# Top-k selection stage: per-half chunk order, score scheduling, and the threshold search

A Trainium2 kernel in raw Bass, reviewed for correctness before it was run.

## The reference

~~~python
import math
import jax, jax.numpy as jnp
from jax import lax
import numpy as np
D_MODEL = 1024
BATCH = 1
SEQ = 2048
DEPTH = 1
DEC_BATCH = 8
DEC_SEQ = 1
PAST_LEN = 512
PAGE_SIZE = 128
D_MIX = D_MODEL
C_CONV = D_MIX // 2
N_HEADS = 8
HEAD_DIM = (D_MIX - C_CONV) // N_HEADS
N_KV_HEADS = 2
GROUP = N_HEADS // N_KV_HEADS
CONV_W = 31
N_IDX_HEADS = 4
IDX_DIM = 64
TOPK_MAX = 256
N_META = 16
NUM_BUCKETS = 32
MAX_DISTANCE = 128
Q_BLOCK = 128
EPS = 1e-6
LN_EPS = 1e-5
PROJ_SIZES = (C_CONV, C_CONV, C_CONV,
              N_HEADS * HEAD_DIM, N_KV_HEADS * HEAD_DIM,
              N_KV_HEADS * HEAD_DIM, N_HEADS * HEAD_DIM,
              N_IDX_HEADS * IDX_DIM, IDX_DIM, N_IDX_HEADS)
PROJ_SPLITS = tuple(int(s) for s in np.cumsum(PROJ_SIZES)[:-1])
D_IN = int(sum(PROJ_SIZES))
kernel_name = "hymba_conformer_dsa_decode_step"
def rmsnorm(x, g):
    xf = x.astype(jnp.float32)
    y = xf * lax.rsqrt(jnp.mean(xf * xf, axis=-1, keepdims=True) + EPS) * g.astype(jnp.float32)
    return y.astype(x.dtype)
def project(xn, w_in):
    B, T = xn.shape[:2]
    h = xn @ w_in
    ua, ub, gc, q, k, v, ga, iq, ik, iw = jnp.split(h, PROJ_SPLITS, axis=-1)
    u = ua * jax.nn.sigmoid(ub)
    q = q.reshape(B, T, N_HEADS, HEAD_DIM)
    k = k.reshape(B, T, N_KV_HEADS, HEAD_DIM)
    v = v.reshape(B, T, N_KV_HEADS, HEAD_DIM)
    iq = iq.reshape(B, T, N_IDX_HEADS, IDX_DIM) * (IDX_DIM ** -0.5)
    iw = iw * (N_IDX_HEADS ** -0.5)
    return u, gc, q, k, v, ga, iq, ik, iw
def conv_branch(u_ext, w, b, ln_g, ln_b):
    y = lax.conv_general_dilated(u_ext, w[:, None, :], window_strides=(1,), padding='VALID',
                                 dimension_numbers=('NWC', 'WIO', 'NWC'),
                                 feature_group_count=C_CONV) + b
    yf = y.astype(jnp.float32)
    mu = jnp.mean(yf, axis=-1, keepdims=True)
    var = jnp.mean(jnp.square(yf - mu), axis=-1, keepdims=True)
    yn = (yf - mu) * lax.rsqrt(var + LN_EPS) * ln_g.astype(jnp.float32) + ln_b.astype(jnp.float32)
    return jax.nn.silu(yn).astype(u_ext.dtype)
def t5_bucket(rel):
    n = jnp.maximum(rel, 0)
    max_exact = NUM_BUCKETS // 2
    large = max_exact + (jnp.log(jnp.maximum(n, 1).astype(jnp.float32) / max_exact)
                         / math.log(MAX_DISTANCE / max_exact)
                         * (NUM_BUCKETS - max_exact)).astype(jnp.int32)
    large = jnp.minimum(large, NUM_BUCKETS - 1)
    return jnp.where(n < max_exact, n, large)
def sparse_attend(q, iq, iw, qpos, k_all, v_all, ik_all, rel_bias, topk):
    B, T = q.shape[:2]
    L = k_all.shape[1]
    kpos = jnp.arange(L, dtype=jnp.int32)
    s = jnp.einsum('bthd,bsd->bths', iq.astype(jnp.float32), ik_all.astype(jnp.float32))
    score = jnp.einsum('bth,bths->bts', iw.astype(jnp.float32), jax.nn.relu(s))
    admissible = kpos[None, :] <= qpos[:, None]
    score = jnp.where(admissible[None], score, -jnp.inf)
    _, idx = lax.top_k(score, topk)
    valid = idx <= qpos[None, :, None]
    gather = jax.vmap(lambda a, i: a[i])
    k_sel = gather(k_all, idx)
    v_sel = gather(v_all, idx)
    qg = q.reshape(B, T, N_KV_HEADS, GROUP, HEAD_DIM)
    logits = jnp.einsum('btngd,btknd->btngk', qg, k_sel).astype(jnp.float32) * (HEAD_DIM ** -0.5)
    bias = rel_bias[t5_bucket(qpos[None, :, None] - idx)]
    bias = jnp.moveaxis(bias.reshape(B, T, topk, N_KV_HEADS, GROUP), 2, -1)
    logits = logits + bias.astype(jnp.float32)
    logits = jnp.where(valid[:, :, None, None, :], logits, -jnp.inf)
    p = jax.nn.softmax(logits, axis=-1)
    o = jnp.einsum('btngk,btknd->btngd', p.astype(v_sel.dtype), v_sel)
    return o.reshape(B, T, N_HEADS * HEAD_DIM)
def to_blocks(a, l_pad, n_blk):
    B, L = a.shape[:2]
    a = jnp.pad(a, ((0, 0), (0, l_pad - L)) + ((0, 0),) * (a.ndim - 2))
    return jnp.moveaxis(a.reshape((B, n_blk, Q_BLOCK) + a.shape[2:]), 1, 0)
def merge(conv_y, gc, attn_o, ga, w_out):
    mix = jnp.concatenate([conv_y * jax.nn.silu(gc), attn_o * jax.nn.silu(ga)], axis=-1)
    return mix @ w_out
def setup_inputs(seed: int = 0) -> dict:
    key = jax.random.key(seed)
    ks = jax.random.split(key, 17)
    n_pages = PAST_LEN // PAGE_SIZE
    n_pool = (DEC_BATCH * n_pages * 5) // 4
    nrm = jax.random.normal
    page_table = jax.random.permutation(ks[6], n_pool)[:DEC_BATCH * n_pages].reshape(DEC_BATCH, n_pages).astype(jnp.int32)
    return {
        "x_prompt": nrm(ks[0], (BATCH, SEQ, D_MODEL), jnp.float32),
        "x_sample": nrm(ks[1], (DEC_BATCH, DEC_SEQ, D_MODEL), jnp.float32),
        "cache_k": nrm(ks[2], (DEPTH, n_pool, PAGE_SIZE, N_KV_HEADS, HEAD_DIM), jnp.float32),
        "cache_v": nrm(ks[3], (DEPTH, n_pool, PAGE_SIZE, N_KV_HEADS, HEAD_DIM), jnp.float32),
        "cache_idx_k": nrm(ks[4], (DEPTH, n_pool, PAGE_SIZE, IDX_DIM), jnp.float32),
        "state_conv": 0.5 * nrm(ks[5], (DEPTH, DEC_BATCH, CONV_W - 1, C_CONV), jnp.float32),
        "page_table": page_table,
        "meta_tokens": nrm(ks[7], (N_META, D_MODEL), jnp.float32),
        "rel_bias": 0.5 * nrm(ks[8], (NUM_BUCKETS, N_HEADS), jnp.float32),
        "norm_g": 1.0 + 0.05 * nrm(ks[9], (DEPTH, D_MODEL), jnp.float32),
        "w_in": nrm(ks[10], (DEPTH, D_MODEL, D_IN), jnp.float32) * D_MODEL ** -0.5,
        "conv_w": nrm(ks[11], (DEPTH, CONV_W, C_CONV), jnp.float32) * CONV_W ** -0.5,
        "conv_b": 0.02 * nrm(ks[12], (DEPTH, C_CONV), jnp.float32),
        "conv_ln_g": 1.0 + 0.05 * nrm(ks[13], (DEPTH, C_CONV), jnp.float32),
        "conv_ln_b": 0.02 * nrm(ks[14], (DEPTH, C_CONV), jnp.float32),
        "w_out": nrm(ks[15], (DEPTH, D_MIX, D_MODEL), jnp.float32) * D_MIX ** -0.5,
        "final_norm_g": 1.0 + 0.05 * nrm(ks[16], (D_MODEL,), jnp.float32),
    }
def reference(x_prompt, x_sample, cache_k, cache_v, cache_idx_k, state_conv, page_table,
              meta_tokens, rel_bias, norm_g, w_in, conv_w, conv_b, conv_ln_g, conv_ln_b,
              w_out, final_norm_g):
    B, S, _ = x_prompt.shape
    L_p = S + N_META
    topk_p = min(TOPK_MAX, L_p // 4)
    n_blk = -(-L_p // Q_BLOCK)
    L_pad = n_blk * Q_BLOCK
    pos_blocks = jnp.arange(L_pad, dtype=jnp.int32).reshape(n_blk, Q_BLOCK)
    DB, T_s, _ = x_sample.shape
    n_pages = page_table.shape[1]
    past = n_pages * cache_k.shape[2]
    L_s = past + T_s
    topk_s = min(TOPK_MAX, L_s // 4)
    pos_s = past + jnp.arange(T_s, dtype=jnp.int32)
    xp = jnp.concatenate([jnp.broadcast_to(meta_tokens[None].astype(x_prompt.dtype), (B, N_META, D_MODEL)),
                          x_prompt], axis=1)
    xs = x_sample
    kp, vp, ikp, cp = [], [], [], []
    ksm, vsm, iks, cs = [], [], [], []
    for l in range(DEPTH):
        xn = rmsnorm(xp, norm_g[l])
        u, gc, q, k, v, ga, iq, ik, iw = project(xn, w_in[l])
        u_ext = jnp.pad(u, ((0, 0), (CONV_W - 1, 0), (0, 0)))
        cy = conv_branch(u_ext, conv_w[l], conv_b[l], conv_ln_g[l], conv_ln_b[l])
        o_blk = lax.map(lambda a: sparse_attend(a[0], a[1], a[2], a[3], k, v, ik, rel_bias, topk_p),
                        (to_blocks(q, L_pad, n_blk), to_blocks(iq, L_pad, n_blk),
                         to_blocks(iw, L_pad, n_blk), pos_blocks))
        o = jnp.moveaxis(o_blk, 0, 1).reshape(B, L_pad, N_HEADS * HEAD_DIM)[:, :L_p]
        xp = xp + merge(cy, gc, o, ga, w_out[l])
        kp.append(k); vp.append(v); ikp.append(ik); cp.append(u_ext[:, -(CONV_W - 1):])
        xn = rmsnorm(xs, norm_g[l])
        u, gc, q, k, v, ga, iq, ik, iw = project(xn, w_in[l])
        u_ext = jnp.concatenate([state_conv[l].astype(u.dtype), u], axis=1)
        cy = conv_branch(u_ext, conv_w[l], conv_b[l], conv_ln_g[l], conv_ln_b[l])
        k_past = cache_k[l][page_table].reshape(DB, past, N_KV_HEADS, HEAD_DIM)
        v_past = cache_v[l][page_table].reshape(DB, past, N_KV_HEADS, HEAD_DIM)
        ik_past = cache_idx_k[l][page_table].reshape(DB, past, IDX_DIM)
        k_all = jnp.concatenate([k_past.astype(k.dtype), k], axis=1)
        v_all = jnp.concatenate([v_past.astype(v.dtype), v], axis=1)
        ik_all = jnp.concatenate([ik_past.astype(ik.dtype), ik], axis=1)
        o = sparse_attend(q, iq, iw, pos_s, k_all, v_all, ik_all, rel_bias, topk_s)
        xs = xs + merge(cy, gc, o, ga, w_out[l])
        ksm.append(k); vsm.append(v); iks.append(ik); cs.append(u_ext[:, -(CONV_W - 1):])
    y_prompt = rmsnorm(xp, final_norm_g)[:, N_META:]
    y_sample = rmsnorm(xs, final_norm_g)
    return (y_prompt, y_sample,
            jnp.stack(kp), jnp.stack(vp), jnp.stack(ikp), jnp.stack(cp),
            jnp.stack(ksm), jnp.stack(vsm), jnp.stack(iks), jnp.stack(cs))
_drawn_inputs = setup_inputs
def setup_inputs(seed=0):
    import zlib
    import numpy as np
    out = dict(_drawn_inputs(seed))
    spreads = {}
    factors = {'rel_bias': 3.731, 'conv_b': 5.936, 'conv_ln_g': 3.434, 'conv_ln_b': 8.0}
    for name, (base, spread) in spreads.items():
        noise = np.random.default_rng([zlib.crc32(name.encode()), seed]).standard_normal(out[name].shape)
        drawn = base * np.exp(spread * noise) if base else spread * noise
        out[name] = __import__('jax').numpy.asarray(drawn.astype(out[name].dtype))
    for name, factor in factors.items():
        out[name] = (out[name] * factor).astype(out[name].dtype)
    return out
~~~

## The kernel before

This version passed the check below.

Parts that the change does not touch are left out, as marked.

~~~python
import concourse.bass as bass
from concourse import mybir
from contextlib import ExitStack
import math
import numpy as np
f32 = mybir.dt.float32
f32r = mybir.dt.float32r
bf16 = mybir.dt.bfloat16
i32 = mybir.dt.int32
ALU = mybir.AluOpType
ACT = mybir.ActivationFunctionType
AX = mybir.AxisListType
D = 1024
KC = D // 128
SEQ, META = 2048, 16
LP = SEQ + META
P = 128
NT = -(-LP // P)
LAST = NT - 1
LREM = LP - LAST * P
SROW, NS = 32, 8
C = 512
CC = C // 128
NH, HD, NKV, GRP = 8, 64, 2, 4
IH = 4
TAPS = 31
PAST, PAGE = 512, 128
NPAGE = PAST // PAGE
LS = PAST + 1
TOPK_P, TOPK_S = 256, 128
NBUCKET = 32
OFF = dict(ua=0, ub=512, gc=1024, q=1536, k=2048, v=2176, ga=2304, iq=2816, ik=3072, iw=3136)
NAT = 2 * 128 + 64 + IH
NEG = -1.0e30
EPS, LN_EPS = 1e-6, 1e-5
HALF = 8
SLOTS = NT - HALF
HALVES = ([[14, 15, 16], [11, 12, 13], [8, 9, 10]], [[5, 6, 7], [2, 3, 4], [0, 1]])
UNIT = 1024
# ... lines 40 to 49 left out
BANDX = 384
CONST_COLS = dict(ident=(0, 128), causal=(128, 128), e8=(256, 64), e4=(320, 32), iota=(352, 24), kk=(376, NT),
                  ones=(393, 128), e8t=(521, 8), band=(529, BANDX), samp=(529 + BANDX, LS))
NCONST = 529
def constants():
# ... lines 55 to 70 left out
    at("iota")[:] = np.tile(np.arange(8), 3)
# ... lines 72 to 84 left out
class Jobs:
    def __init__(self, jobs, slots=4):
        self.jobs, self.slots = jobs, slots
    def count(self, n, kinds):
        return sum(1 for j in self.jobs[:n] if j[0] in kinds)
def project_norm_and_keys(nc, t, mem):
# ... lines 91 to 98 left out
    J = Jobs(jobs)
    with ExitStack() as ctx:
        sb = lambda n, s, d=f32: ctx.enter_context(nc.sbuf_tensor(n, s, d))
        sem = lambda n: ctx.enter_context(nc.semaphore(n))
# ... lines 103 to 113 left out
        psum = ctx.enter_context(nc.psum_tensor("psum0", [128, 4, UNIT], f32))
# ... lines 115 to 132 left out
        def _(sp):
# ... lines 134 to 149 left out
            for i in range(NT):
                if i + 2 < NT:
                    load_x(i + 2)
                if i < HALF:
                    sp.wait_ge(dve_job, J.count(J.jobs.index(("xT", i)) + 1, ("xT", "ikT")))
                    sp.dma_start(t.d_xh[i], mem.xh[:, slot(i)].rearrange("p c t -> p (c t)").bitcast(f32)).then_inc(spill[i], 16)
                    sp.dma_start(t.d_xl[i], mem.xl[:, slot(i)].rearrange("p c t -> p (c t)").bitcast(f32)).then_inc(spill[i], 16)
# ... lines 157 to 172 left out
        def _(pool):
# ... lines 174 to 182 left out
            for i in range(NT):
# ... lines 184 to 186 left out
                pool.wait_ge(sq_done, i + 1)
                nc.gpsimd.tensor_scalar(ms[:, i:i + 1], ssq[:, i:i + 1], 1.0 / D, EPS, ALU.mult, ALU.add).then_inc(pool_step, 1)
                pool.wait_ge(pool_step, i + 2)
                nc.gpsimd.tensor_tensor(out=rstd[:, i:i + 1], in0=ms[:, i:i + 1], in1=mhalf[:, :], op=ALU.pow).then_inc(rstd_done, 1)
        @block.scalar
        def _(act):
# ... lines 193 to 200 left out
            for n, (kind, i) in enumerate(J.jobs):
                if kind == "xT" and i + 1 < NT:
                    square(i + 1)
                act.wait_ge(pe_job, n + 1)
                u = psum[:, n % 4]
                if kind == "xT":
# ... lines 207 to 220 left out
        def _(dve):
            def scale(i):
                dve.wait_ge(rstd_done, i + 1)
                if i >= 2:
                    dve.wait_ge(pe_job, J.jobs.index(("xT", i - 2)) + 1)
                nc.vector.tensor_scalar(xs[:, i % 2, :], xst[:, i % 2, :], rstd[:, i:i + 1], None, ALU.mult).then_inc(xs_done, 1)
            scale(0)
            for n, (kind, i) in enumerate(J.jobs):
# ... lines 229 to 241 left out
        def _(pe):
            ident = part(mem.cst, "ident")
            for n, (kind, i) in enumerate(J.jobs):
                u = psum[:, n % 4]
                if n >= 4:
                    pe.wait_ge(act_job, n - 3)
                    if J.count(n - 3, ("xT", "ikT")):
                        pe.wait_ge(dve_job, J.count(n - 3, ("xT", "ikT")))
                if kind == "xT":
                    if n == 0:
                        pe.wait_ge(c_in, 32)
                    pe.wait_ge(xs_done, i + 1)
                    for c in range(KC):
                        last = nc.tensor.transpose(u[:, c * P:(c + 1) * P], xs[:, i % 2, c * P:(c + 1) * P], ident)
                elif kind == "nat":
                    if i == 0:
                        pe.wait_ge(w_lo, 1)
                    pe.wait_ge(dve_job, J.count(J.jobs.index(("xT", i)) + 1, ("xT", "ikT")))
                    xh, xl = mem.xh[:, slot(i)], mem.xl[:, slot(i)]
                    for c in range(KC):
                        for k, (a, b) in enumerate(((xh, wnh), (xh, wnl), (xl, wnh))):
                            last = nc.tensor.matmul(u[:, 0:NAT], a[:, c, :], b[:, c, :], start=(c == 0 and k == 0),
                                                    stop=(c == KC - 1 and k == 2))
                else:
                    pe.wait_ge(nat_done, i + 1)
                    last = nc.tensor.transpose(u[:, 0:128], natst[:, i % 2, 256:384], ident)
                last.then_inc(pe_job, 1)
CHUNKS = [("iq", 0), ("iq", 1)] + [("q", j) for j in range(4)] + [(a, j) for j in range(4) for a in ("ub", "ua")] + \
         [(a, j) for a in ("gc", "ga") for j in range(4)]
SCORE_AT = {(0, 2): 0, (0, 10): 1, (0, 18): 2, (1, 8): 3, (1, 16): 4}
GROUPS = [[16, 15, 14], [13, 12, 11], [10, 9, 8], [7, 6, 5], [4, 3, 2]]
SEARCH = 6
def chunk_columns(name, j):
    if name in ("q", "ga"):
        return [(OFF[name] + 64 * j, 64), (OFF[name] + 256 + 64 * j, 64)]
    return [(OFF[name] + 128 * j, 128)]
def select_jobs():
    jobs = []
    for h, blocks in enumerate(HALVES):
        for c, (name, j) in enumerate(CHUNKS):
            if (h, c) in SCORE_AT:
                g = SCORE_AT[h, c]
                if g == 0:
                    jobs += [("we", 0)] + [("page", b) for b in range(NS)] + [("ss", 0), ("sw", 0)]
                jobs += [("score", i, head, a, n) for i in GROUPS[g] for head in range(IH) for a, n in pieces(i)]
            jobs += [("proj", h, c, b) for b in range(len(blocks))]
    return jobs
def project_and_select(nc, t, mem):
    jobs = select_jobs()
    uses = [(h, c) for h in range(2) for c in range(len(CHUNKS))]
    first = {}
    lastjob = {}
    for n, j in enumerate(jobs):
        if j[0] == "proj":
            first.setdefault((j[1], j[2]), n)
            lastjob[j[1], j[2]] = n
    W3 = 3 * P
    with ExitStack() as ctx:
        sb = lambda n, s, d=f32: ctx.enter_context(nc.sbuf_tensor(n, s, d))
        sem = lambda n: ctx.enter_context(nc.semaphore(n))
# ... lines 302 to 317 left out
        we = sb("we", [SROW + NS, NS * IH])
        ws = sb("ws", [NS * IH, NS])
        sscore = sb("sscore", [SROW + NS, LS])
        ptab = sb("ptab", [1, NS * NPAGE], i32)
        G3 = lambda n, *s, d=f32: sb(n, [128, *s], d)
        amax, lo, hi, T = G3("amax", 3), G3("lo", 2, 3), G3("hi", 2, 3), G3("T", 2, 3)
        kt, k4, slope, sum4 = G3("kt", 3), G3("k4", 3), G3("slope", 3), G3("sum4", 3)
        m8s, m8, hot = G3("m8s", 3, 4, 8), G3("m8", 3, 8), G3("hot", 3, 8)
        gap, num, jj, jc, more, rest = G3("gap", 2, 3), G3("num", 3), G3("jj", 3), G3("jc", 3), G3("more", 3), G3("rest", 3)
        above, tie_room, ok = G3("above", 3), G3("tie_room", 3), G3("ok", 3)
        ge, lt, upd = G3("ge", 3, d=i32), G3("lt", 3, d=i32), G3("upd", 3, d=i32)
        gef, fall = G3("gef", 3), G3("fall", 3, d=i32)
        flag, flagT, flag1, flagi = G3("flag", 32), G3("flagT", 32), G3("flag1", 1), G3("flagi", 1, d=i32)
        psum = ctx.enter_context(nc.psum_tensor("psum1", [128, 4, UNIT], f32))
        kp = scores[:, :, :].rearrange("p a b -> p (a b)")
        ikp = kp[:, 0:NS * NPAGE * 64].rearrange("p (n d) -> p n d", d=64)
        ikTs = kp[0:64, NS * NPAGE * 64:NS * NPAGE * 64 + NS * PAST].rearrange("p (b s) -> p b s", b=NS)
        w_ld = [sem(f"w_ld{s}") for s in range(2)]
        x_ld = [sem(f"x_ld{s}") for s in range(HALF)]
        w_mul, w_hi, w_lo = sem("w_mul1"), sem("w_hi1"), sem("w_lo1")
        pe_job, act_job = sem("pe_job1"), sem("act_job1")
        staged, combined = sem("staged"), sem("combined")
        out_s = [sem(f"out_s{s}") for s in range(2)]
        iq_in = sem("iq_in")
        relu_done, added = sem("relu_done"), sem("added")
        pages_in, zero_pad, iks_done, we_done = sem("pages_in"), sem("zero_pad"), sem("iks_done"), sem("we_done")
        ptab_in, page_copied, srelu, ws_done, ss_done = sem("ptab_in"), sem("page_copied"), sem("srelu"), sem("ws_done"), sem("ss_done")
        mask_ready = sem("mask_ready")
        mask_out = [sem(f"mask_out{s}") for s in range(3)]
        qpad_done, qs_out = sem("qpad_done"), sem("qs_out")
        staged_jobs = [(n, CHUNKS[j[2]][0], CHUNKS[j[2]][1], j[1], j[3]) for n, j in enumerate(jobs) if j[0] == "proj"
                       and CHUNKS[j[2]][0] != "ub"]
        stage_no = {s[0]: m for m, s in enumerate(staged_jobs)}
        dmas = lambda kind: 4 if kind in ("iq", "q") else 1
        def slot_written(eng, m):
            eng.wait_ge(out_s[m % 2], 16 * sum(dmas(s[1]) for s in staged_jobs[m % 2:m + 1:2]))
        def slots(h, b):
            tiles = HALVES[h][b]
            return tiles[0] - (HALF if h == 0 else 0), len(tiles)
        score_jobs = [n for n, j in enumerate(jobs) if j[0] == "score"]
        score_no = {n: m for m, n in enumerate(score_jobs)}
        act_no = lambda n: n + 1 - sum(1 for s in staged_jobs if s[0] <= n)
        block = ctx.enter_context(nc.Block())
        @block.sync
        def _(sp):
            w3 = t.w_in[0].rearrange("(c p) n -> p c n", p=128)
            def load_w(n):
                h, c = uses[n]
                if n >= 2:
                    sp.wait_ge(w_lo, n - 1)
                cols = chunk_columns(*CHUNKS[c])
                at = 0
                for a, k in cols:
                    sp.dma_start(wst[:, n % 2, :, at:at + k], w3[:, :, a:a + k]).then_inc(w_ld[n % 2], 32 // len(cols))
                    at += k
            load_w(0)
            load_w(1)
            sp.dma_start(ptab[:, :], t.page_table.rearrange("b n -> (b n)").unsqueeze(0)).then_inc(ptab_in, 16)
            sp.wait_ge(ptab_in, 16)
            pool_pages = t.cache_idx_k.shape[1]
            for b in range(NS):
                for g in range(NPAGE):
                    n = b * NPAGE + g
                    v = sp.value_load(ptab[0:1, n:n + 1], min_val=0, max_val=pool_pages - 1)
                    sp.dma_start(ikp[:, n, :], t.cache_idx_k[0, bass.ds(v, 1)].rearrange("o s d -> (o s) d")).then_inc(pages_in, 16)
            def write_masks(g):
                for k, i in enumerate(GROUPS[g]):
                    sp.wait_ge(mask_ready, 3 * g + k + 1)
                    sp.dma_start(t.d_mask[i, :, 0:width(i)], scores[:, k, :].bitcast(bf16)[:, 0:width(i)]).then_inc(mask_out[k], 16)
            for n, (h, c) in enumerate(uses):
                if SCORE_AT.get((h, c)):
                    write_masks(SCORE_AT[h, c] - 1)
                if n + 2 < len(uses):
                    load_w(n + 2)
                if n == len(CHUNKS):
                    sp.wait_ge(pe_job, lastjob[0, len(CHUNKS) - 1] + 1)
                    for i in range(HALF - 1, -1, -1):
                        sp.dma_start(mem.xh[:, i].rearrange("p c t -> p (c t)").bitcast(f32), t.d_xh[i]).then_inc(x_ld[i], 16)
                        sp.dma_start(mem.xl[:, i].rearrange("p c t -> p (c t)").bitcast(f32), t.d_xl[i]).then_inc(x_ld[i], 16)
                for m, (job, kind, j, hh, b) in enumerate(staged_jobs):
                    if (hh, jobs[job][2]) != (h, c):
                        continue
                    s0, k = slots(hh, b)
                    cols = slice(s0 * P, (s0 + k) * P)
                    tiles = HALVES[hh][b]
                    tok = slice(tiles[0] * P, (tiles[-1] + 1) * P)
                    sp.wait_ge(combined, m + 1)
                    s = m % 2
                    if kind in ("iq", "q"):
                        if kind == "iq" and hh == 1 and j == 0 and b == 0:
                            sp.wait_ge(pe_job, max(x for x in score_jobs if jobs[x][1] in GROUPS[2]) + 1)
                        for part_no, src in enumerate((hst, lst)):
                            for side in range(2):
                                rows = slice(64 * side, 64 * side + 64)
                                to = slice(64 * part_no, 64 * part_no + 64)
                                if kind == "iq":
                                    sp.dma_start(iqs[to, 2 * j + side, cols].bitcast(f32),
                                                 src[rows, s, 0:k * P].bitcast(f32)).then_inc(out_s[s], 16)
                                else:
# ... lines 417 to 420 left out
                    else:
                        dst = {"ua": t.d_u, "gc": t.d_gc, "ga": t.d_ga}[kind]
                        sp.dma_start(dst[j, :, tok], ust[:, s, 0:k * P]).then_inc(out_s[s], 16)
                if (h, c) == (0, 5):
# ... lines 425 to 433 left out
        def _(pool):
# ... lines 435 to 437 left out
            nc.gpsimd.tensor_tensor(out=iks[:, :], in0=mem.ikh[0:64, own].bitcast(f32), in1=mem.ikl[0:64, own].bitcast(f32),
                                    op=ALU.add).then_inc(iks_done, 1)
            def gain(n):
                pool.wait_ge(w_ld[n % 2], 32 * (n // 2 + 1))
# ... lines 442 to 450 left out
            for n, (h, c) in enumerate(uses):
# ... lines 452 to 455 left out
                for m, (job, kind, j, hh, b) in enumerate(staged_jobs):
# ... lines 457 to 460 left out
                    pool.wait_ge(staged, m + 1)
                    if kind in ("iq", "q"):
                        nc.gpsimd.tensor_tensor(out=lst[:, s, 0:k], in0=fst[:, s, 0:k], in1=hst[:, s, 0:k].bitcast(f32),
                                                op=ALU.subtract).then_inc(combined, 1)
                    elif kind == "ua":
                        if m >= 2:
                            slot_written(pool, m - 2)
# ... lines 468 to 473 left out
        def _(act):
            def high(n):
                act.wait_ge(w_mul, n + 1)
                if n >= 2:
                    act.wait_ge(pe_job, lastjob[uses[n - 2]] + 1)
                nc.scalar.activation(wh[:, n % 2], wst[:, n % 2], ACT.Copy).then_inc(w_hi, 1)
            high(0)
            for n, job in enumerate(jobs):
                if job[0] == "proj" and job[3] == 0:
                    c = uses.index(job[1:3])
                    if c + 1 < len(uses):
                        high(c + 1)
                act.wait_ge(pe_job, n + 1)
                u = psum[:, n % 4]
                if job[0] == "proj":
                    _, h, c, b = job
                    kind, j = CHUNKS[c]
                    k = slots(h, b)[1] * P
                    if kind == "ub":
                        if j or h:
                            act.wait_ge(combined, 1 + max(m for m, s in enumerate(staged_jobs) if s[0] < n and s[1] == "ua"))
                        nc.scalar.activation(sig[:, b, 0:k], u[:, 0:k], ACT.Sigmoid).then_inc(act_job, 1)
                        continue
                    m = stage_no[n]
                    s = m % 2
                    if m >= 2:
                        act.wait_ge(combined, m - 1)
                        slot_written(act, m - 2)
                    if kind in ("iq", "q"):
                        if h == 0 and b == 0:
                            cols = u[:, 2 * P + SROW:2 * P + SROW + NS]
                            act.wait_ge(zero_pad, 2)
                            if kind == "iq":
                                for side in range(2):
                                    nc.scalar.activation(iqpad[:, 2 * j + side::NS * IH + IH], cols[64 * side:64 * side + 64],
                                                         ACT.Copy, scale=0.125)
                            else:
                                for side in range(2):
                                    rows = slice(64 * side, 64 * side + 64)
                                    nc.scalar.activation(qpad[rows, j + 4 * side::NS * NH + NH], cols[rows],
                                                         ACT.Copy, scale=0.125).then_inc(qpad_done, 1)
                        nc.scalar.activation(fst[:, s, 0:k], u[:, 0:k], ACT.Copy, scale=0.125)
                        nc.scalar.activation(hst[:, s, 0:k], u[:, 0:k], ACT.Copy, scale=0.125).then_inc(staged, 1)
                    elif kind == "ua":
                        nc.scalar.activation(fst[:, s, 0:k], u[:, 0:k], ACT.Copy).then_inc(staged, 1)
                    else:
# ... lines 520 to 535 left out
        def _(pe):
# ... lines 537 to 542 left out
            for n, job in enumerate(jobs):
# ... lines 544 to 587 left out
                elif job[0] == "sw":
                    arrived(n - 1)
                    nc.tensor.matmul(u[SROW:SROW + NS, 0:PAST], ws[:, :], r[0:NS * IH, 0, 0:PAST], start=True, stop=True)
                    last = nc.tensor.matmul(u[SROW:SROW + NS, PAST:LS], ws[:, :], r[0:NS * IH, 0, PAST:LS], start=True, stop=True)
                last.then_inc(pe_job, 1)
        @block.vector
        def _(dve):
            V = nc.vector
            dr = V.drain
            B3 = lambda ap: ap.unsqueeze(1).to_broadcast([128, 2, 3])
            B8 = lambda ap: ap.unsqueeze(2).to_broadcast([128, 3, 8])
            TT = lambda out, a, b, op: V.tensor_tensor(out=out, in0=a, in1=b, op=op)
            own = slice(SROW, SROW + NS)
            TT(we[own, :].rearrange("p (b h) -> p b h", h=IH), part(mem.cst, "e4")[own].rearrange("p (b h) -> p b h", h=IH),
               mem.iw[own, LAST].unsqueeze(1).to_broadcast([NS, NS, IH]), ALU.mult).then_inc(we_done, 1)
            V.memset(flag[:, :], 0.0)
            sw_job = jobs.index(("sw", 0))
            m = 0
            for gno, tiles in enumerate(GROUPS):
                for c, i in enumerate(tiles):
                    if gno:
                        dve.wait_ge(mask_out[c], 16 * gno)
                    for head in range(IH):
                        for a, n in pieces(i):
                            dve.wait_ge(act_job, act_no(score_jobs[m]))
                            if head:
# ... lines 614 to 616 left out
                            if head == 0:
                                V.tensor_scalar(o, r[:, m % 2, 0:n], w, None, ALU.mult).then_inc(added, 1)
                            else:
                                V.scalar_tensor_tensor(o, r[:, m % 2, 0:n], w, o, ALU.mult, ALU.add).then_inc(added, 1)
                            m += 1
                dr()
                for c, i in enumerate(tiles):
                    V.tensor_reduce(amax[:, c:c + 1], scores[:, c, 0:width(i)], AX.X, ALU.max, apply_absolute_value=True)
                    V.tensor_copy(kt[:, c:c + 1], part(mem.cst, "kk")[:, i:i + 1])
                dr()
                for c, i in enumerate(tiles):
                    k = width(i) - i * P
                    o = scores[:, c, i * P:i * P + k]
                    TT(o, o, part(mem.cst, "causal")[:, 0:k], ALU.add)
                    if i == LAST:
                        dve.wait_ge(act_job, act_no(sw_job))
                        dr()
                        V.tensor_reduce(amax[own, c:c + 1], sscore[own, :], AX.X, ALU.max, apply_absolute_value=True)
                        V.memset(scores[own, c, :], NEG)
                        dr()
# ... lines 637 to 654 left out
                def inside():
# ... lines 656 to 661 left out
                    dr()
                    V.copy_predicated(out=T[:, 0, :], mask=fall[:, :], data=jj[:, :])
                    dr()
                def count(at, into):
                    for c, i in enumerate(tiles):
                        V.tensor_scalar(hit[:, 0:width(i)], scores[:, c, 0:width(i)], at[:, c:c + 1] if len(at.shape) == 2 else at[:, c], 0.0,
                                        ALU.is_ge, ALU.add, accum_out=into[:, c:c + 1])
                        dr()
                def narrow():
                    count(T[:, 0, :], T[:, 1, :])
                    TT(ge[:, :], T[:, 1, :], kt[:, :], ALU.is_ge)
                    TT(lt[:, :], T[:, 1, :], kt[:, :], ALU.is_lt)
                    dr()
                    V.copy_predicated(out=lo[:, :, :], mask=B3(ge[:, :]), data=T[:, :, :])
                    V.copy_predicated(out=hi[:, :, :], mask=B3(lt[:, :]), data=T[:, :, :])
                    dr()
                inside()
                narrow()
                V.tensor_scalar(gef[:, :], ge[:, :], 8.0, -4.0, ALU.mult, ALU.add)
                TT(num[:, :], T[:, 1, :], k4[:, :], ALU.subtract)
                dr()
                TT(num[:, :], num[:, :], gef[:, :], ALU.add)
                dr()
                TT(num[:, :], num[:, :], slope[:, :], ALU.mult)
                dr()
                TT(T[:, 0, :], T[:, 0, :], num[:, :], ALU.add)
                dr()
                inside()
                narrow()
                with V.Fori(0, SEARCH - 2):
                    TT(gap[:, :, :], lo[:, :, :], hi[:, :, :], ALU.subtract)
                    TT(num[:, :], lo[:, 1, :], k4[:, :], ALU.subtract)
                    dr()
                    V.reciprocal(jj[:, :], gap[:, 1, :])
                    TT(num[:, :], num[:, :], gap[:, 0, :], ALU.mult)
                    dr()
                    TT(num[:, :], num[:, :], jj[:, :], ALU.mult)
                    dr()
                    TT(T[:, 0, :], lo[:, 0, :], num[:, :], ALU.subtract)
                    dr()
                    TT(T[:, 0, :], T[:, 0, :], hi[:, 0, :], ALU.min)
                    dr()
                    narrow()
                def eight_below():
                    for c, i in enumerate(tiles):
                        s = scores[:, c, 0:width(i)]
                        V.tensor_scalar(run[:, 0:width(i)], s, hi[:, 0, c:c + 1], NEG, ALU.is_ge, ALU.mult)
                        dr()
                        TT(run[:, 0:width(i)], run[:, 0:width(i)], s, ALU.add)
                        dr()
                        V.max(m8[:, c, :], run[:, 0:width(i)])
                        dr()
                    TT(jj[:, :], kt[:, :], hi[:, 1, :], ALU.subtract)
                    dr()
                    V.tensor_scalar(more[:, :], jj[:, :], 8.0, None, ALU.is_gt)
                    dr()
                    TT(more[:, :], more[:, :], ok[:, :], ALU.is_gt)
                    dr()
                    V.tensor_reduce(flag[:, 0:1], more[:, :], AX.X, ALU.max)
                    dr()
                    V.transpose(flagT[:, :], flag[:, :])
                    dr()
                    V.reduce_max(flag1[:, :], flagT[:, :], AX.X)
                    dr()
                    V.tensor_copy(flagi[:, :], flag1[:, :])
                    dr()
                    return sum(V.value_load(flagi[32 * q:32 * q + 1, 0:1], min_val=0, max_val=1) for q in range(4))
                V.memset(ok[:, :], 0.0)
                dr()
                left = V.alloc_register(f"left{gno}")
                V.reg_mov(left, eight_below())
                with V.While(left):
                    V.tensor_copy(T[:, 0, :], m8[:, :, 7])
                    dr()
                    count(T[:, 0, :], T[:, 1, :])
                    TT(gef[:, :], T[:, 1, :], kt[:, :], ALU.is_lt)
                    dr()
                    TT(upd[:, :], gef[:, :], more[:, :], ALU.mult)
                    TT(num[:, :], more[:, :], gef[:, :], ALU.is_gt)
                    dr()
                    TT(ok[:, :], ok[:, :], num[:, :], ALU.max)
                    V.copy_predicated(out=hi[:, :, :], mask=B3(upd[:, :]), data=T[:, :, :])
                    dr()
                    V.reg_mov(left, eight_below())
                V.tensor_scalar(jc[:, :], jj[:, :], 8.0, -1.0, ALU.min, ALU.add)
                dr()
                TT(hot[:, :, :], part(mem.cst, "iota").rearrange("p (c e) -> p c e", e=8), B8(jc[:, :]), ALU.is_equal)
                dr()
                TT(hot[:, :, :], hot[:, :, :], m8[:, :, :], ALU.mult)
                dr()
                V.tensor_reduce(T[:, 0, :], hot[:, :, :], AX.X, ALU.add)
                dr()
                TT(hot[:, :, :], m8[:, :, :], B8(T[:, 0, :]), ALU.is_gt)
                dr()
                V.tensor_reduce(above[:, :], hot[:, :, :], AX.X, ALU.add)
                dr()
                TT(tie_room[:, :], jj[:, :], above[:, :], ALU.subtract)
                dr()
                for c, i in enumerate(tiles):
                    w = width(i)
                    s, e, k = scores[:, c, 0:w], hit[:, 0:w], run[:, 0:w]
                    V.tensor_scalar(e, s, T[:, 0, c:c + 1], None, ALU.is_equal)
                    dr()
                    V.tensor_tensor_scan(k, e, e, 0.0, ALU.add, ALU.max)
                    dr()
                    V.scalar_tensor_tensor(k, k, tie_room[:, c:c + 1], e, ALU.is_le, ALU.mult)
                    dr()
                    V.scalar_tensor_tensor(k, s, T[:, 0, c:c + 1], k, ALU.is_gt, ALU.add)
                    dr()
                    V.tensor_scalar(scores[:, c, :].bitcast(bf16)[:, 0:w], k, -1.0, -NEG, ALU.add, ALU.mult).then_inc(mask_ready, 1)
                    dr()
TILE_ORDER = [LAST] + list(range(LAST - 1, -1, -1))
HALFW = NT * P // 2
def attend_and_convolve(nc, t, mem):
    pairs = [(i, j) for i in TILE_ORDER for j in range(GRP)]
    NP_ = len(pairs)
# ... lines 778 to 798 left out
    LW = NT * P
    with ExitStack() as ctx:
        sb = lambda n, s, d=f32: ctx.enter_context(nc.sbuf_tensor(n, s, d))
        sem = lambda n: ctx.enter_context(nc.semaphore(n))
# ... lines 803 to 805 left out
        L = sb("L", [128, 4, LW])
# ... lines 807 to 842 left out
        U = ctx.enter_context(nc.psum_tensor("psU", [128, 2, UNIT], f32))
        PT = ctx.enter_context(nc.psum_tensor("psT", [128, 2, 512], f32))
        OT = ctx.enter_context(nc.psum_tensor("psO", [128, 2, 512], f32))
# ... lines 846 to 866 left out
        def _(sp):
# ... lines 868 to 893 left out
            def load_tile(n):
# ... lines 895 to 900 left out
                if i >= 2:
                    sp.dma_start(mask[:, s, 0:width(i)], t.d_mask[i, :, 0:width(i)]).then_inc(m_in[s], 16)
            def load_u(e, units, dst, s):
                c, h = units[e]
# ... lines 905 to 959 left out
        def _(pool):
            G = nc.gpsimd
# ... lines 962 to 986 left out
            for n, i in enumerate(TILE_ORDER):
# ... lines 988 to 997 left out
                G.tensor_tensor(out=bm[:, s, :, 0:k], in0=band[:, :, j0:j0 + k],
                                in1=mask[:, s, a:a + k].unsqueeze(1).to_broadcast([128, NH, k]), op=ALU.add).then_inc(bm_ready, 1)
                for _ in range(per_tile):
                    if tap < len(pconv) * TAPS:
# ... lines 1002 to 1007 left out
        def _(act):
            A = nc.scalar
# ... lines 1010 to 1040 left out
            for p, (i, j) in enumerate(pairs):
                for b, k in groups(i):
                    job = ("T", p, b, k)
                    n = t_no[job]
                    act.wait_ge(pe_pv, NS + 1 + max(0, n - 2))
                    kk = min(P, width(i) - b * P)
                    m = 2 * k * P
# ... lines 1048 to 1058 left out
        def _(dve):
            V = nc.vector
            dr = V.drain
            TT = lambda out, a, b, op: V.tensor_tensor(out=out, in0=a, in1=b, op=op)
# ... lines 1063 to 1074 left out
            dr()
            V.tensor_reduce(smx[:, :], sS[:, :], AX.X, ALU.max, negate=True).then_inc(s_neg, 1)
            dve.wait_ge(s_exp, 1)
            V.reciprocal(ssum[:, :], ssum[:, :])
            dr()
            V.tensor_scalar(sS[:, :], sS[:, :], ssum[:, 0:1], None, ALU.mult).then_inc(s_norm, 1)
            dr()
            V.tensor_scalar(spick[:, :], part(mem.cst, "e8t")[0:NS * NH, 0:NS], sS[:, PAST:LS], None, ALU.mult).then_inc(spick_done, 1)
            dve.wait_ge(pe_pv, NS + 1)
            for side in range(2):
# ... lines 1085 to 1126 left out
            for p, (i, j) in enumerate(pairs):
# ... lines 1128 to 1135 left out
                for side in range(2):
# ... lines 1137 to 1150 left out
                    dr()
                    V.tensor_reduce(nm[:, b:b + 1], mx[:, b, 0:m], AX.X, ALU.max, negate=True).then_inc(nm_ready, 1)
                if p and pairs[p - 1][1] == GRP - 1:
                    nn = tile_no[pairs[p - 1][0]]
# ... lines 1155 to 1169 left out
        def _(pe):
            ident = part(mem.cst, "ident")
            T = nc.tensor
# ... lines 1173 to 1192 left out
            S = take_u(("S", 0))
# ... lines 1194 to 1290 left out
BLOCKS = [[LAST]] + [list(range(i, i + 4)) for i in range(0, LAST, 4)]
def mix_out(nc, t, mem):
    order = [i for b in BLOCKS for i in b]
    NB = len(BLOCKS)
    UW = LP - (TAPS - 1)
    SB = NS // 2 * (TAPS - 1)
    with ExitStack() as ctx:
        sb = lambda n, s, d=f32: ctx.enter_context(nc.sbuf_tensor(n, s, d))
        sem = lambda n: ctx.enter_context(nc.semaphore(n))
# ... lines 1300 to 1325 left out
        O = ctx.enter_context(nc.psum_tensor("psO3", [128, 2, D], f32))
        ST = ctx.enter_context(nc.psum_tensor("psS3", [128, 2, 512], f32))
        M = ctx.enter_context(nc.psum_tensor("psM3", [128, 2, 512], f32))
# ... lines 1329 to 1361 left out
        def _(sp):
# ... lines 1363 to 1374 left out
            def load_block(k):
# ... lines 1376 to 1380 left out
                sp.dma_start(y[:, k % 2, :, 0:w], t.d_y[:, :, tok].rearrange("c p t -> p c t")).then_inc(y_in[k % 2], 16)
                sp.dma_start(gc[:, k % 2, :, 0:w], t.d_gc[:, :, tok].rearrange("c p t -> p c t")).then_inc(y_in[k % 2], 16)
            def load_am(n):
                if n >= 2:
# ... lines 1385 to 1438 left out
        def _(pool):
            G = nc.gpsimd
# ... lines 1441 to 1451 left out
            for what, k in schedule:
                if what == "c":
                    w = len(BLOCKS[k]) * P
                    pool.wait_ge(swish_in, k + 1)
                    chained(G.tensor_tensor(out=z[:, :, 0:w], in0=z[:, :, 0:w], in1=tmp[:, :, 0:w], op=ALU.mult))
                    G.tensor_tensor(out=gc[:, k % 2, :, 0:w], in0=z[:, :, 0:w], in1=gc[:, k % 2, :, 0:w], op=ALU.mult).then_inc(block_done, 1)
                elif what == "tile":
                    b, e = block_of[k]
# ... lines 1460 to 1466 left out
        def _(act):
            A = nc.scalar
# ... lines 1469 to 1525 left out
        def _(dve):
            V = nc.vector
            dr = V.drain
            TT = lambda out, a, b, op: V.tensor_tensor(out=out, in0=a, in1=b, op=op)
# ... lines 1530 to 1551 left out
            for what, k in schedule:
                if what == "tile":
# ... lines 1554 to 1556 left out
                    if n >= 2:
                        dve.wait_ge(fin_done, n - 1)
                    TT(res[:, s, :], O[:, s, :], xr[:, s, :], ALU.add).then_inc(res_done, 1)
                    if n:
                        finish(n - 1)
# ... lines 1562 to 1575 left out
        def _(pe):
            ident = part(mem.cst, "ident")
            ones = part(mem.cst, "ones")
            T = nc.tensor
# ... lines 1580 to 1628 left out
class OnChip:
    def __init__(self, cst, g=None, iw=None, xh=None, xl=None, ikh=None, ikl=None):
        self.cst, self.g, self.iw, self.xh, self.xl, self.ikh, self.ikl = cst, g, iw, xh, xl, ikh, ikl
def build(nc, t):
    scratch = lambda name, shape, dt: nc.dram_tensor(name, shape, dt, kind="Internal").ap()
# ... lines 1634 to 1644 left out
    with ExitStack() as ctx:
        sb = lambda n, s, d=f32: ctx.enter_context(nc.sbuf_tensor(n, s, d))
        cst = sb("cst", [128, NCONST])
        with ExitStack() as proj:
            sp = lambda n, s, d=f32: proj.enter_context(nc.sbuf_tensor(n, s, d))
# ... lines 1650 to 1659 left out
STAGES = 4
INS = ["x_prompt", "x_sample", "cache_k", "cache_v", "cache_idx_k", "state_conv", "page_table", "meta_tokens", "rel_bias",
       "norm_g", "w_in", "conv_w", "conv_b", "conv_ln_g", "conv_ln_b", "w_out", "final_norm_g"]
OUTS = [("y_prompt", (1, SEQ, D)), ("y_sample", (NS, 1, D)), ("nk_p", (1, 1, LP, NKV, HD)), ("nv_p", (1, 1, LP, NKV, HD)),
        ("nik_p", (1, 1, LP, 64)), ("nconv_p", (1, 1, TAPS - 1, C)), ("nk_s", (1, NS, 1, NKV, HD)),
        ("nv_s", (1, NS, 1, NKV, HD)), ("nik_s", (1, NS, 1, 64)), ("nconv_s", (1, NS, TAPS - 1, C))]
def declare(nc, shapes):
    shape_of = dict(OUTS)
    def inp(name):
        shape, dt = shapes[name]
        return nc.dram_tensor(f"in_{name}", shape, dt, kind="ExternalInput").ap()
    def out(name):
        return nc.dram_tensor(f"out_{name}", shape_of[name], f32, kind="ExternalOutput").ap()
# ... lines 1673 to 1713 left out
~~~

## The change

The change spreads the five score groups so that the vector engine has more projection work to hide behind. The second half projects its index queries later, and weight loads are issued ahead of the mask writes. The threshold search gets damped interpolation and two explicit probes, at a tiny positive value and at zero, because the rectified scores have many exact-zero ties. The clean-up loop reuses `narrow()` and stops on ties by comparing `lo` with the eighth value below `hi`, which removes the `ok` state.

~~~diff
--- before.py
+++ after.py
@@ -265,21 +265,26 @@
                 else:
                     pe.wait_ge(nat_done, i + 1)
                     last = nc.tensor.transpose(u[:, 0:128], natst[:, i % 2, 256:384], ident)
                 last.then_inc(pe_job, 1)
-CHUNKS = [("iq", 0), ("iq", 1)] + [("q", j) for j in range(4)] + [(a, j) for j in range(4) for a in ("ub", "ua")] + \
-         [(a, j) for a in ("gc", "ga") for j in range(4)]
-SCORE_AT = {(0, 2): 0, (0, 10): 1, (0, 18): 2, (1, 8): 3, (1, 16): 4}
+_IQ = [("iq", 0), ("iq", 1)]
+_REST = [("q", j) for j in range(4)] + [(a, j) for j in range(4) for a in ("ub", "ua")] + \
+        [(a, j) for a in ("gc", "ga") for j in range(4)]
+IQ_AT = 6
+CHUNKS = (_IQ + _REST, _REST[:IQ_AT] + _IQ + _REST[IQ_AT:])
+NCHUNK = len(CHUNKS[0])
+SCORE_AT = {(0, 2): 0, (0, 14): 1, (1, 4): 2, (1, 12): 3, (1, 18): 4}
 GROUPS = [[16, 15, 14], [13, 12, 11], [10, 9, 8], [7, 6, 5], [4, 3, 2]]
-SEARCH = 6
+SEARCH = [8, 8, 8, 8, 9]
+TINY = 1e-30
 def chunk_columns(name, j):
     if name in ("q", "ga"):
         return [(OFF[name] + 64 * j, 64), (OFF[name] + 256 + 64 * j, 64)]
     return [(OFF[name] + 128 * j, 128)]
 def select_jobs():
     jobs = []
     for h, blocks in enumerate(HALVES):
-        for c, (name, j) in enumerate(CHUNKS):
+        for c, (name, j) in enumerate(CHUNKS[h]):
             if (h, c) in SCORE_AT:
                 g = SCORE_AT[h, c]
                 if g == 0:
                     jobs += [("we", 0)] + [("page", b) for b in range(NS)] + [("ss", 0), ("sw", 0)]
@@ -287,9 +292,9 @@
             jobs += [("proj", h, c, b) for b in range(len(blocks))]
     return jobs
 def project_and_select(nc, t, mem):
     jobs = select_jobs()
-    uses = [(h, c) for h in range(2) for c in range(len(CHUNKS))]
+    uses = [(h, c) for h in range(2) for c in range(NCHUNK)]
     first = {}
     lastjob = {}
     for n, j in enumerate(jobs):
         if j[0] == "proj":
@@ -323,9 +328,9 @@
         amax, lo, hi, T = G3("amax", 3), G3("lo", 2, 3), G3("hi", 2, 3), G3("T", 2, 3)
         kt, k4, slope, sum4 = G3("kt", 3), G3("k4", 3), G3("slope", 3), G3("sum4", 3)
         m8s, m8, hot = G3("m8s", 3, 4, 8), G3("m8", 3, 8), G3("hot", 3, 8)
         gap, num, jj, jc, more, rest = G3("gap", 2, 3), G3("num", 3), G3("jj", 3), G3("jc", 3), G3("more", 3), G3("rest", 3)
-        above, tie_room, ok = G3("above", 3), G3("tie_room", 3), G3("ok", 3)
+        above, tie_room, tiny, zero = G3("above", 3), G3("tie_room", 3), G3("tiny", 3), G3("zero", 3)
         ge, lt, upd = G3("ge", 3, d=i32), G3("lt", 3, d=i32), G3("upd", 3, d=i32)
         gef, fall = G3("gef", 3), G3("fall", 3, d=i32)
         flag, flagT, flag1, flagi = G3("flag", 32), G3("flagT", 32), G3("flag1", 1), G3("flagi", 1, d=i32)
         psum = ctx.enter_context(nc.psum_tensor("psum1", [128, 4, UNIT], f32))
@@ -344,10 +349,10 @@
         ptab_in, page_copied, srelu, ws_done, ss_done = sem("ptab_in"), sem("page_copied"), sem("srelu"), sem("ws_done"), sem("ss_done")
         mask_ready = sem("mask_ready")
         mask_out = [sem(f"mask_out{s}") for s in range(3)]
         qpad_done, qs_out = sem("qpad_done"), sem("qs_out")
-        staged_jobs = [(n, CHUNKS[j[2]][0], CHUNKS[j[2]][1], j[1], j[3]) for n, j in enumerate(jobs) if j[0] == "proj"
-                       and CHUNKS[j[2]][0] != "ub"]
+        staged_jobs = [(n, *CHUNKS[j[1]][j[2]], j[1], j[3]) for n, j in enumerate(jobs) if j[0] == "proj"
+                       and CHUNKS[j[1]][j[2]][0] != "ub"]
         stage_no = {s[0]: m for m, s in enumerate(staged_jobs)}
         dmas = lambda kind: 4 if kind in ("iq", "q") else 1
         def slot_written(eng, m):
             eng.wait_ge(out_s[m % 2], 16 * sum(dmas(s[1]) for s in staged_jobs[m % 2:m + 1:2]))
@@ -364,9 +369,9 @@
             def load_w(n):
                 h, c = uses[n]
                 if n >= 2:
                     sp.wait_ge(w_lo, n - 1)
-                cols = chunk_columns(*CHUNKS[c])
+                cols = chunk_columns(*CHUNKS[h][c])
                 at = 0
                 for a, k in cols:
                     sp.dma_start(wst[:, n % 2, :, at:at + k], w3[:, :, a:a + k]).then_inc(w_ld[n % 2], 32 // len(cols))
                     at += k
@@ -384,14 +389,14 @@
                 for k, i in enumerate(GROUPS[g]):
                     sp.wait_ge(mask_ready, 3 * g + k + 1)
                     sp.dma_start(t.d_mask[i, :, 0:width(i)], scores[:, k, :].bitcast(bf16)[:, 0:width(i)]).then_inc(mask_out[k], 16)
             for n, (h, c) in enumerate(uses):
+                if n + 2 < len(uses):
+                    load_w(n + 2)
                 if SCORE_AT.get((h, c)):
                     write_masks(SCORE_AT[h, c] - 1)
-                if n + 2 < len(uses):
-                    load_w(n + 2)
-                if n == len(CHUNKS):
-                    sp.wait_ge(pe_job, lastjob[0, len(CHUNKS) - 1] + 1)
+                if n == NCHUNK:
+                    sp.wait_ge(pe_job, lastjob[0, NCHUNK - 1] + 1)
                     for i in range(HALF - 1, -1, -1):
                         sp.dma_start(mem.xh[:, i].rearrange("p c t -> p (c t)").bitcast(f32), t.d_xh[i]).then_inc(x_ld[i], 16)
                         sp.dma_start(mem.xl[:, i].rearrange("p c t -> p (c t)").bitcast(f32), t.d_xl[i]).then_inc(x_ld[i], 16)
                 for m, (job, kind, j, hh, b) in enumerate(staged_jobs):
@@ -486,9 +491,9 @@
                 act.wait_ge(pe_job, n + 1)
                 u = psum[:, n % 4]
                 if job[0] == "proj":
                     _, h, c, b = job
-                    kind, j = CHUNKS[c]
+                    kind, j = CHUNKS[h][c]
                     k = slots(h, b)[1] * P
                     if kind == "ub":
                         if j or h:
                             act.wait_ge(combined, 1 + max(m for m, s in enumerate(staged_jobs) if s[0] < n and s[1] == "ua"))
@@ -600,8 +605,10 @@
             own = slice(SROW, SROW + NS)
             TT(we[own, :].rearrange("p (b h) -> p b h", h=IH), part(mem.cst, "e4")[own].rearrange("p (b h) -> p b h", h=IH),
                mem.iw[own, LAST].unsqueeze(1).to_broadcast([NS, NS, IH]), ALU.mult).then_inc(we_done, 1)
             V.memset(flag[:, :], 0.0)
+            V.memset(tiny[:, :], TINY)
+            V.memset(zero[:, :], 0.0)
             sw_job = jobs.index(("sw", 0))
             m = 0
             for gno, tiles in enumerate(GROUPS):
                 for c, i in enumerate(tiles):
@@ -687,21 +694,33 @@
                 TT(T[:, 0, :], T[:, 0, :], num[:, :], ALU.add)
                 dr()
                 inside()
                 narrow()
-                with V.Fori(0, SEARCH - 2):
+                def between():
                     TT(gap[:, :, :], lo[:, :, :], hi[:, :, :], ALU.subtract)
                     TT(num[:, :], lo[:, 1, :], k4[:, :], ALU.subtract)
                     dr()
                     V.reciprocal(jj[:, :], gap[:, 1, :])
+                    dr()
+                    TT(num[:, :], num[:, :], jj[:, :], ALU.mult)
+                    dr()
+                    V.tensor_scalar(num[:, :], num[:, :], 0.75, 0.125, ALU.mult, ALU.add)
+                    dr()
                     TT(num[:, :], num[:, :], gap[:, 0, :], ALU.mult)
                     dr()
-                    TT(num[:, :], num[:, :], jj[:, :], ALU.mult)
-                    dr()
                     TT(T[:, 0, :], lo[:, 0, :], num[:, :], ALU.subtract)
                     dr()
-                    TT(T[:, 0, :], T[:, 0, :], hi[:, 0, :], ALU.min)
-                    dr()
+                for op_lo, op_hi, guess in ((ALU.is_le, ALU.is_gt, tiny), (ALU.is_lt, ALU.is_equal, zero)):
+                    between()
+                    V.tensor_scalar(gef[:, :], lo[:, 0, :], 0.0, None, op_lo)
+                    dr()
+                    V.scalar_tensor_tensor(upd[:, :], hi[:, 0, :], TINY, gef[:, :], op_hi, ALU.mult)
+                    dr()
+                    V.copy_predicated(out=T[:, 0, :], mask=upd[:, :], data=guess[:, :])
+                    dr()
+                    narrow()
+                with V.Fori(0, SEARCH[gno] - 4):
+                    between()
                     narrow()
                 def eight_below():
                     for c, i in enumerate(tiles):
                         s = scores[:, c, 0:width(i)]
@@ -711,12 +730,13 @@
                         dr()
                         V.max(m8[:, c, :], run[:, 0:width(i)])
                         dr()
                     TT(jj[:, :], kt[:, :], hi[:, 1, :], ALU.subtract)
+                    TT(num[:, :], lo[:, 0, :], m8[:, :, 7], ALU.is_ge)
                     dr()
                     V.tensor_scalar(more[:, :], jj[:, :], 8.0, None, ALU.is_gt)
                     dr()
-                    TT(more[:, :], more[:, :], ok[:, :], ALU.is_gt)
+                    TT(more[:, :], more[:, :], num[:, :], ALU.is_gt)
                     dr()
                     V.tensor_reduce(flag[:, 0:1], more[:, :], AX.X, ALU.max)
                     dr()
                     V.transpose(flagT[:, :], flag[:, :])
@@ -725,24 +745,14 @@
                     dr()
                     V.tensor_copy(flagi[:, :], flag1[:, :])
                     dr()
                     return sum(V.value_load(flagi[32 * q:32 * q + 1, 0:1], min_val=0, max_val=1) for q in range(4))
-                V.memset(ok[:, :], 0.0)
-                dr()
                 left = V.alloc_register(f"left{gno}")
                 V.reg_mov(left, eight_below())
                 with V.While(left):
                     V.tensor_copy(T[:, 0, :], m8[:, :, 7])
                     dr()
-                    count(T[:, 0, :], T[:, 1, :])
-                    TT(gef[:, :], T[:, 1, :], kt[:, :], ALU.is_lt)
-                    dr()
-                    TT(upd[:, :], gef[:, :], more[:, :], ALU.mult)
-                    TT(num[:, :], more[:, :], gef[:, :], ALU.is_gt)
-                    dr()
-                    TT(ok[:, :], ok[:, :], num[:, :], ALU.max)
-                    V.copy_predicated(out=hi[:, :, :], mask=B3(upd[:, :]), data=T[:, :, :])
-                    dr()
+                    narrow()
                     V.reg_mov(left, eight_below())
                 V.tensor_scalar(jc[:, :], jj[:, :], 8.0, -1.0, ALU.min, ALU.add)
                 dr()
                 TT(hot[:, :, :], part(mem.cst, "iota").rearrange("p (c e) -> p c e", e=8), B8(jc[:, :]), ALU.is_equal)
~~~

## The check

The check is the build for the chip, then a run in the instruction-level simulator with its race detector on. The run must end, and the outputs must be finite and agree with the reference within bounds. The ways it can end:

A. it passes
B. a data race: two accesses to the same memory (SBUF, PSUM or DRAM) that nothing orders, a PSUM bank conflict among them
C. a semaphore race: a wait that different increments can meet, or an increment or clear that is not ordered with a wait and can change what the wait sees
D. deadlock or hang: instructions wait on each other for ever, whether the build finds the cycle, the simulator stops, or the run times out
E. NaN or inf turns up in an output or on the way
F. wrong values: finite, but they differ from the reference by more than the check allows
G. a read of memory that was never written or still holds another tile's data, or an access out of bounds
H. the build refuses the kernel: no space, an operand or instruction that the hardware rules do not allow, or a check of the builder such as low-precision accumulation
I. the chip stops the program with an error

## The review, before the run

**Overwriting `iqs`.** Half 0 fills slots 0–8 and half 1 reuses slots 0–7. Group 2 (tiles 10, 9, 8) reads half 0's values and is now scored at (1,4). `_REST[:6]` is q0–q3, ub0, ua0, so half 1's iq chunks sit at 6 and 7. Before the first of them, SP waits on `max(x for x in score_jobs if jobs[x][1] in GROUPS[2]) + 1`, computed from the job list, so the order holds. Groups 3 and 4, at (1,12) and (1,18), come after those chunks.

**SP order and deadlock.** `load_w(n + 2)` now precedes `write_masks` and needs `w_lo >= n + 1`, chunk n's own low part. ACT runs `high(n)` at the first job of chunk n-1, before any score job placed ahead of chunk n. The wait therefore does not need the vector engine to finish its group. `write_masks` falls at (0,14), (1,4), (1,12) and (1,18) for groups 0–3. Each precedes the staged DMAs of its chunk, and the matching `mask_out` waits of 16·gno are met in order. The wait for group 2 at (1,6) follows `write_masks(1)` at (1,4), so no cycle is visible. `load_w` into `wst[n % 2]` is still held by `w_lo`.

**Staging slots.** Each half still has 54 staged jobs. New neighbours are ga→q, ua0→iq0 and iq1→ub1. ACT waits on `combined` m-1 and `slot_written(act, m - 2)`. Pool writes `lst` only after `staged` m+1, and waits on `slot_written(pool, m - 2)` for `ust`. `slot_written` counts from `staged_jobs`, so it follows the new order. `sig` is guarded by the latest earlier ua, also computed.

**Positional constants.** `(h, c) == (0, 5)` is still q3 because half 0's order is unchanged. The `iqpad` and `qpad` writes are limited to half 0.

**Vector-engine hazards.** In `between()`, `gap` and `num` are drained before use. `jj`, both scalings of `num`, and `T` each have a `dr()`. The `gef`→`upd`→`copy_predicated`→`narrow` chain is drained. The comparison `TT(num[:, :], lo[:, 0, :], m8[:, :, 7], ALU.is_ge)` follows the drain after `V.max`. `tiny` and `zero` are written at the start.

**Missing clamp.** The old `min` with `hi` is gone. If `k4` is kt-4, then lo count kt and hi count kt-1 give a fraction of 4, scaled to 3.125, so `T` passes `hi`. Its count is still below kt, so `hi` moves up with its true count. That costs passes but keeps count(lo) ≥ kt > count(hi). `gap[:, 1]` therefore stays at least 1 and the reciprocal is finite.

**Stopping rule.** If `jj > 8` and `lo >= m8[7]`, at least kt scores are ≥ `m8[7]`, while at most hi-count + 7 exceed it. The threshold is exactly `m8[7]`, which is what `jc = 7` picks. If the count at `m8[7]` is below kt, `hi` falls strictly; otherwise `lo` becomes `m8[7]` and the row stops. Finished rows with `jj <= 8` have count(`m8[7]`) ≥ kt, so only `lo` changes. Rows with fewer than eight values below `hi` give -1e30, whose count is the full width.

**Zero probes.** 1e-30 is a normal fp32 value, and the memset and the immediate round alike. A failed equality would only skip the zero probe. Later shrinkage stays above the subnormal range.

**Shapes and space.** Masks remain int32, and the `[128,3]` views match. One `[128,3]` tensor is added net.

**Least trust.** The omitted PE score branch must wait for the `iqs` DMAs. If it found them by chunk index (h,1) rather than by name in `staged_jobs`, group 3's own wait would not cover half 1's iq. An omitted use of the old flat `CHUNKS[c]` would break the build. The visible code derives such counts from job lists, and every visible use is updated.

A 0.76, B 0.06, C 0.02, D 0.05, E 0.02, F 0.04, G 0.01, H 0.03, I 0.01

Forecast: A

## The result

The version passed the check.

## Why

The change holds because its moved pieces moved together, and because every drop in the search state is covered by an invariant.

**Index queries of the second half.** Group 2 is now scored at `(1, 4)` from values that half 1 later overwrites. SP guards the overwrite with `sp.wait_ge(pe_job, max(x for x in score_jobs if jobs[x][1] in GROUPS[2]) + 1)`. `IQ_AT = 6` puts half 1's iq chunks at 6 and 7, after that score. Had they stayed at 0 and 1, SP would wait at `(1, 0)` for a score job that the tensor engine reaches only at `(1, 4)`. The unsent staging DMAs would then hold ACT in `slot_written(act, m - 2)`, and the run would hang (not run).

**Weight loads ahead of mask writes.** In code order on SP, `load_w(16)` at n = 14 now stands before `write_masks(0)`. It waits for `w_lo` 15, which covers chunks 0 to 14. ACT makes chunk 14's high part at the first job of chunk 13, ahead of group 1's score jobs. So the load does not need the vector engine to start group 1.

One more on that wait value would need chunk 15. Its high part is made at chunk 14's first projection, behind group 1's scores. Those scores need the vector engine past `dve.wait_ge(mask_out[c], 16 * gno)`, which only `write_masks(0)` satisfies. SP would wait for ACT, ACT for the vector engine, and the vector engine for SP (not run).

**Per-half chunk lists.** The weight columns come from `CHUNKS[h][c]`, the evacuation kind from the same expression, and `staged_jobs` from `CHUNKS[j[1]][j[2]]`. Reading half 0's list for the weight columns alone would pair a chunk's weights with another kind's destination and give wrong values. Reading it for the evacuation kind or `staged_jobs` alone would leave `stage_no[n]` without an entry, at `(1, 4)` or `(1, 6)`, and stop the build (not run).

**Interpolation.** The old code let a multiply run beside `V.reciprocal(jj...)`, because that multiply did not read `jj`. The new order multiplies by `jj` at once and adds a `dr()` between the two. Without that drain the read of `jj` would be unordered (not run).

**Dropped clamp.** `narrow()` sets `lo` only where the count is at least `kt`, and `hi` only where it is below. So, given a starting bracket that holds, which the left-out lines set, the count gap stays at least 1 and the reciprocal is finite, even when a guess passes `hi`. A guess beyond `hi` costs only progress.

**Zero probes.** If `TINY` becomes `hi` and zero becomes `lo`, the scores left in the bracket lie in [0, `TINY`), where the exact-zero ties are. `copy_predicated` copies the same value that the comparison uses, so `ALU.is_equal` can match.

**Stopping rule.** With `jj > 8`, the wanted value is at most `m8[:, :, 7]`. If `lo >= m8[:, :, 7]` it is also at least that, so `jc` = 7 picks it. Otherwise `narrow()` either moves `hi` down by at least eight values or sets `lo` to `m8[:, :, 7]`, which stops the row. The loop therefore ends without `ok`.

The pass does not show how often the zero probes fire, how many trips the `While` loop takes, or whether the new schedule is faster. The meaning of `k4` as `kt` minus 4 is an inference; the bracketing argument does not depend on it. The tensor engine's wait for the second half's `iqs` data is supported by the pass and not by a trace here.

## On a chip

The stop rule and zero probes need exact comparisons around 1e-30 and exact counts, and the pass shows these only as the simulator models them; nothing shown settles them on silicon. The Trainium skill's VectorE page reports stale data in a same-engine read after write, which a semaphore, one intervening VectorE operation or strict ordering each removed, and this code relies on `dr()`, whose strength there no run above shows on a chip.

## The review in hindsight

The forecast was right. Two steps decided it: placing half 1's iq chunks at 6 and 7 against the group 2 score at `(1, 4)`, and the proof that `lo >= m8[7]` with `jj > 8` fixes the threshold exactly.

The paragraph on SP order reached the right conclusion by a general argument. It said that `load_w(n + 2)` needs chunk n's low part, and that ACT makes chunk n's high part before the score jobs ahead of chunk n. It did not put numbers on n = 14, where the load now stands in front of `write_masks(0)` and a wait one chunk higher would close a cycle. The general argument covers that case; the numbers show how narrow the margin is.

The place it trusted least, the tensor engine's wait for the second half's index queries, was a fair choice, and the pass answers it.

## What to carry to other kernels

When work is moved to a later point in a static schedule, list every wait that names it and check that nothing the moved work needs now stands behind that wait in the waiter's own order. When two waits of one queue are swapped, work out with numbers whether the one now first depends on what the second releases. When a search loses a clamp or a stop flag, restate the bracket invariant and, for a loop without a fixed trip count (here the `While`), show that each trip either shrinks it or stops.
